# A change to a kernel

A Trainium2 kernel in Tile for eight cores. Each change is traced through the code before it is run; then its result is given, and at the end why.

## The inputs

From the reference program:

~~~python
D_MODEL = 1024
BATCH = 1
SEQ = 512
DEPTH = 1
CHUNK = 64
N_HEADS = 8
HEAD_DIM = 64
D_ATTN = N_HEADS * HEAD_DIM
LEFT_CHUNKS = 8
BAND = (LEFT_CHUNKS + 1) * CHUNK
REL_CLIP = 128
N_REL = 2 * REL_CLIP + 1
D_CONV = D_MODEL // 2
CONV_W = 31
N_BRANCH = 2
D_IN = 2 * D_CONV + 3 * D_ATTN + N_BRANCH * D_MODEL
PEER_HEADS = 8
PEER_NKEYS = 128
PEER_N = PEER_NKEYS * PEER_NKEYS
PEER_DQ = 256
PEER_DH = PEER_DQ // 2
PEER_TOPK = 16
PEER_BLOCK = 128
EPS = 1e-6
NEG_INF = -1e30
kernel_name = 'hybrid_conv_chunkattn_peer_adaln'
_drawn_inputs = setup_float32
def setup_float32(seed: int = 0) -> dict:
    key = jax.random.key(0)
    ks = jax.random.split(key, 24)
    f32 = jnp.float32
    def nrm(k, shape, scale):
        return jax.random.normal(k, shape, f32) * scale
    L, D = DEPTH, D_MODEL
    return {
        'x': nrm(ks[0], (BATCH, SEQ, D), 1.0),
        'c': nrm(ks[1], (BATCH, D), 1.0),
        'w_ada': nrm(ks[2], (L, D, 6 * D), 0.5 * D ** -0.5),
        'b_ada': nrm(ks[3], (L, 6 * D), 0.02),
        'norm1_g': 1.0 + nrm(ks[4], (L, D), 0.1),
        'norm2_g': 1.0 + nrm(ks[5], (L, D), 0.1),
        'w_in': nrm(ks[6], (L, D, D_IN), D ** -0.5),
        'conv_dw': nrm(ks[7], (L, CONV_W, D_CONV), CONV_W ** -0.5),
        'conv_b': nrm(ks[8], (L, D_CONV), 0.02),
        'conv_ln_g': 1.0 + nrm(ks[9], (L, D_CONV), 0.1),
        'conv_ln_b': nrm(ks[10], (L, D_CONV), 0.02),
        'w_conv_out': nrm(ks[11], (L, D_CONV, D), D_CONV ** -0.5),
        'q_norm_g': 1.0 + nrm(ks[12], (L, HEAD_DIM), 0.1),
        'k_norm_g': 1.0 + nrm(ks[13], (L, HEAD_DIM), 0.1),
        'rel_bias': nrm(ks[14], (L, N_HEADS, N_REL), 0.5),
        'w_attn_out': nrm(ks[15], (L, D_ATTN, D), D_ATTN ** -0.5),
        'w_out': nrm(ks[16], (L, D, D), D ** -0.5),
        'peer_wq': nrm(ks[17], (L, D, PEER_HEADS * PEER_DQ), D ** -0.5),
        'peer_keys': nrm(ks[18], (L, PEER_HEADS, 2, PEER_NKEYS, PEER_DH), PEER_DH ** -0.5),
        'peer_u': nrm(ks[19], (L, PEER_N, D), D ** -0.5),
        'peer_v': nrm(ks[20], (L, PEER_N, D), PEER_HEADS ** -0.5),
    }
def setup_float32(seed=0):
    import zlib
    import numpy as np
    out = dict(_drawn_inputs(seed))
    spreads = {}
    factors = {'b_ada': 4.096,
     'norm1_g': 4.14,
     'norm2_g': 2.697,
     'conv_b': 8.0,
     'conv_ln_g': 4.216,
     'conv_ln_b': 23.077,
     'q_norm_g': 8.0,
     'k_norm_g': 8.0,
     'rel_bias': 4.995}
    for name, (base, spread) in spreads.items():
        noise = np.random.default_rng([zlib.crc32(name.encode()), seed]).standard_normal(out[name].shape)
        drawn = base * np.exp(spread * noise) if base else spread * noise
        out[name] = __import__('jax').numpy.asarray(drawn.astype(out[name].dtype))
    for name, factor in factors.items():
        out[name] = (out[name] * factor).astype(out[name].dtype)
    return out
def setup_inputs():
    return {k: jnp.asarray(v).astype(jnp.bfloat16) for k, v in setup_float32(0).items()}
~~~

## The kernel

This version passes the check below. Parts that the changes do not touch are left out, as marked.

~~~python
from concourse import mybir
import concourse.bass as bass
from concourse.masks import make_identity
BF = mybir.dt.bfloat16
F32 = mybir.dt.float32
U32 = mybir.dt.uint32
ALU = mybir.AluOpType
AF = mybir.ActivationFunctionType
AX = mybir.AxisListType
EN = mybir.EngineType
GROUPS = [list(range(8))]
EPS = 1e-6
# ... lines 13 to 19 left out
def kernel(tc, ins, outs):
    nc = tc.nc
    V, S, T, P, Q = nc.vector, nc.scalar, nc.tensor, nc.gpsimd, nc.sync
    def exchange(dst, src, **kw):
        red = "reduce" in kw
        with tc.collective(replica_groups=GROUPS, shared_outs=[dst], shared_ins=[src] if red else [], sems=1) as cc:
            (r,) = cc.sems
            inc = cc.remote_dma_broadcast_einops(dst, src, remote_sem=r, **kw)
            cc.wait_inc(r, inc, acquire=[dst], acquire_for_writing=[src] if red else [])
    def exchanges(*parts):
        with tc.collective(replica_groups=GROUPS, shared_outs=[p[0] for p in parts], sems=len(parts)) as cc:
            incs = []
            for (dst, src, kw), r in zip(parts, cc.sems):
                incs.append((r, cc.remote_dma_broadcast_einops(dst, src, remote_sem=r, **kw), dst))
            for r, inc, dst in incs:
                cc.wait_inc(r, inc, acquire=[dst])
    x, w_in = ins["x"], ins["w_in"]
    with tc.sbuf_pool(name="const", bufs=1) as cst, tc.sbuf_pool(name="big", bufs=1) as big, \
            tc.psum_pool(name="ps", bufs=8) as psp, tc.tile_pool(name="dr", bufs=1, space=bass.MemoryType.DRAM) as drp, \
            tc.manual_schedule(engines={EN.PE, EN.Activation, EN.DVE, EN.SP, EN.Pool}):
        def bank(dt=F32):
            return psp.tile([128, 512] if dt == F32 else [128, 1024], dt, tag="b", name="b")
        wa = big.tile([128, 16384], BF, tag="r1", name="xa")
        xt = wa[:, 6144:10240].rearrange("p (t n) -> p t n", t=4)
        wab = wa[:, 10240:12288].rearrange("p (b n) -> p b n", b=8)
        wqkv = wa[:, 12288:13824].rearrange("p (b n) -> p b n", b=8)
        wgt = wa[:, 13824:15872].rearrange("p (b n) -> p b n", b=8)
        wad = [wa[:, 0:2048].rearrange("p (b n) -> p b n", b=8), wa[:, 2048:6144].rearrange("p (b n) -> p b n", b=8)]
        ust = big.tile([128, 16, 1024], BF, tag="r2", name="ust")
        wy = big.tile([128, 16, 1024], BF, tag="wv", name="wy")
        wco, wao, wot = wy[:, 0:4, :], wy[:, 4:8, :], wy[:, 8:16, :]
        wqh = cst.tile([128, 8, 256], BF, name="wqh")
        keyT = cst.tile([128, 2, 128], BF, name="keyT")
        fr = tc.sbuf_pool(name="front", bufs=1)
# ... lines 54 to 59 stand in the diff
        S.activation(out=dmy[:], in_=epst[:], func=AF.Tanh)
        brows = frp.tile([72, 128], BF, name="brows")
        rows_of = lambda n: ins[n][0, :].rearrange("(b p) -> b p", p=128)
        S.dma_start(out=brows[0:48, :], in_=rows_of("b_ada"))
        S.dma_start(out=brows[48:56, :], in_=rows_of("norm1_g"))
        ident = cst.tile([128, 128], BF, name="ident")
        make_identity(nc, ident[:])
        rb = frp.tile([1, 257], BF, name="rb")
        cw = frp.tile([16, 2, 64], BF, name="cw")
        P.memset(cw[:], 0.0)
        def load_x(t):
            Q.dma_start(out=xt[:, t, :], in_=x[0, 128 * t:128 * t + 128, :])
        def load_ada(h):
            w = 256 + 256 * h
# ... lines 74 to 84 stand in the diff
            Q.dma_start(out=dst, in_=w_in[0, :, bass.ds(pid * n + base, n)].rearrange("(b p) n -> p b n", p=128))
        for j in range(2):
            wcol(wqkv[:, :, 64 * j:64 * j + 64], 1024 + 512 * j, 64)
        qkg = frp.tile([128, 2, 64], BF, name="qkg")
        for j, n in enumerate(("q_norm_g", "k_norm_g")):
            P.dma_start(out=qkg[:, j, :], in_=ins[n][0:1, :].to_broadcast([128, 64]))
        P.dma_start(out=brows[56:64, :], in_=rows_of("norm2_g"))
        P.dma_start(out=brows[64:68, :], in_=rows_of("conv_ln_g"))
        P.dma_start(out=brows[68:72, :], in_=rows_of("conv_ln_b"))
        cbrow = frp.tile([1, 64], BF, name="cbrow")
        xo = frp.tile([64, 1024], BF, name="xo")
# ... lines 96 to 104 stand in the diff
            Q.dma_start(out=mb[:], in_=bass.AP(fap.tensor, fap.offset, [[1, 128], [1, 512]]))
            load_ada(1)
            Q.dma_start(out=cbrow[:], in_=ins["conv_b"][0:1, bass.ds(pid * 64, 64)])
            load_u(0)
            Q.dma_start(out=wao, in_=ins["w_attn_out"][0].rearrange("(b p) n -> p b n", p=128))
            Q.dma_start(out=wco, in_=ins["w_conv_out"][0].rearrange("(b p) n -> p b n", p=128))
# ... lines 111 to 117 stand in the diff
        def loads_b():
            load_u(2)
            Q.dma_start(out=wqh[:], in_=ins["peer_wq"][0, :, bass.ds(pid * 256, 256)].rearrange("(b p) n -> p b n", p=128))
            Q.dma_start(out=kst[:], in_=ins["peer_keys"][0, bass.ds(pid, 1)].rearrange("h z k d -> k (h z) d"))
            load_u(3)
        identf = cst.tile([128, 128], F32, name="identf")
        V.tensor_copy(out=identf[:], in_=ident[:])
        flip = cst.tile([128, 128], BF, name="flip")
        P.memset(flip[:], 0.0)
        P.affine_select(out=flip[:], in_=flip[:], compare_op=ALU.not_equal, fill=1.0, base=-127,
                        pattern=[[1, 128]], channel_multiplier=1)
        onesf = cst.tile([128, 128], F32, name="onesf")
        V.memset(onesf[:], 1.0)
        onesb = cst.tile([128, 128], BF, name="onesb")
        V.memset(onesb[:], 1.0)
        meanb = cst.tile([128, 128], BF, name="meanb")
        V.memset(meanb[:], 1.0 / 1024)
        mhalf = cst.tile([128, 1], F32, name="mhalf")
        V.memset(mhalf[:], -0.5)
        cf = frp.tile([128, 3, 8], F32, name="cf")
        chl = frp.tile([128, 8, 2], BF, name="chl")
        S.activation(out=cf[:, 0, :], in_=ccol[:], func=AF.Tanh, scale=0.5)
        S.activation(out=dmy[:], in_=epst[:], func=AF.Sqrt)
        V.scalar_tensor_tensor(out=cf[:, 1, :], in0=cf[:, 0, :], scalar=1.0, in1=ccol[:], op0=ALU.add, op1=ALU.mult)
        V.tensor_scalar(out=cf[:, 2, :], in0=cf[:, 1, :], scalar1=0.5, scalar2=None, op0=ALU.mult)
        V.tensor_copy(out=chl[:, :, 0], in_=cf[:, 2, :])
        V.tensor_tensor(out=chl[:, :, 1], in0=cf[:, 2, :], in1=chl[:, :, 0], op=ALU.subtract)
        fdr = drp.tile([1, 640], BF, name="fdr")
        mb = frp.tile([128, 512], BF, name="mb")
        frow = frp.tile([1, 640], BF, name="frow")
        def bias_row():
            V.tensor_copy(out=frow[:, 0:384], in_=rb[:, 256:257].to_broadcast([1, 384]))
            pc, pf = bank(BF), bank()
            rc = frp.tile([128, 2], BF, name="rc")
            for k in range(2):
                T.transpose(pc[:, 2 * k:2 * k + 1], rb[:, 128 - 128 * k:256 - 128 * k], ident[0:1, 0:1])
            V.tensor_copy(out=rc[:], in_=pc[:, 0:4].rearrange("p (a b) -> p a b", b=2)[:, :, 0])
            for k in range(2):
                T.matmul(pf[0:1, 128 * k:128 * k + 128], lhsT=rc[:, k:k + 1], rhs=flip[:], start=True, stop=True)
            V.tensor_copy(out=frow[:, 384:640], in_=pf[0:1, 0:256])
        f1 = tc.sbuf_pool(name="f1", bufs=1)
        f1p = f1.__enter__()
        ss = frp.tile([128, 4], F32, name="ss")
        rs = frp.tile([128, 3, 4], F32, name="rs")
        rh = frp.tile([128, 4], BF, name="rh")
# ... lines 163 to 169 stand in the diff
                    S.activation(out=junk[:], in_=xt[:, t, :], func=AF.Square, accum_out=ss[:, t:t + 1])
            r = slice(t0, t1)
            S.activation(out=rs[:, 0, r], in_=ss[:, r], func=AF.Sqrt, scale=1.0 / 1024, bias=epst[:])
            V.reciprocal(out=rs[:, 0, r], in_=rs[:, 0, r])
# ... lines 174 to 179 stand in the diff
        def modcols(h):
            n = 2 + 2 * h
            pm = bank()
            for k in range(n):
                for b in range(8):
                    T.matmul(pm[:, 2 * k:2 * k + 2], lhsT=wad[h][:, b, 128 * k:128 * k + 128], rhs=chl[:, b, :], start=b == 0, stop=b == 7)
            mc = frp.tile([128, n], F32, name="mc%d" % h)
            V.tensor_reduce(out=mc[:], in_=pm[:, 0:2 * n].rearrange("p (k z) -> p k z", z=2), axis=AX.X, op=ALU.add)
            return mc
        xrs = []
        def scaled(b, r):
            if b == len(xrs):
                xrs.append(bank())
# ... lines 193 to 217 stand in the diff
        mod = cst.tile([128, 48], F32, name="mod")
# ... lines 219 to 224 stand in the diff
            copier = [V.tensor_copy, V.tensor_copy, P.tensor_copy, S.copy, V.tensor_copy, P.tensor_copy, S.copy, V.tensor_copy]
            def wide(b):
                h32 = hp.tile([128, 512], F32, name="h32")
                S.activation(out=h32[:], in_=xrs[b][:], func=AF.Identity, scale=a1[:, b:b + 1], bias=mod[:, b:b + 1])
                h32s.append(h32)
            def low(b):
                for t in range(4):
                    T.matmul(pq[t][:, 0:128], lhsT=hls[b][:, 128 * t:128 * t + 128], rhs=wqkv[:, b, 0:128], start=False, stop=b == 7)
            hls = []
            for b in range(4):
                wide(b)
            pq = [bank() for _ in range(4)]
            copier[0](out=hh[:, 0, :], in_=h32s[0][:])
            for b in range(8):
                if b < 7:
                    copier[b + 1](out=hh[:, b + 1, :], in_=h32s[b + 1][:])
                hl = hp.tile([128, 512], BF, name="hl")
                hls.append(hl)
                V.tensor_tensor(out=hl[:], in0=h32s[b][:], in1=hh[:, b, :], op=ALU.subtract)
                for t in range(4):
                    T.matmul(pq[t][:, 0:192], lhsT=hh[:, b, 128 * t:128 * t + 128], rhs=wqkv[:, b, :], start=b == 0, stop=False)
# ... lines 246 to 251 left out
        qk = frp.tile([128, 4, 128], F32, name="qk")
        vv = frp.tile([128, 4, 64], BF, name="vv")
        ssq = frp.tile([128, 8], F32, name="ssq")
# ... lines 255 to 263 left out
        P.tensor_tensor(out=dtap[:], in0=id2[:].unsqueeze(1).to_broadcast([128, 16, 64]),
                        in1=wtap[:].unsqueeze(2).to_broadcast([128, 16, 64]), op=ALU.mult)
        iom = cst.tile([128, 128, 16], BF, name="iom")
        a2 = cst.tile([128, 8], F32, name="a2")
        ga1 = cst.tile([128, 8], F32, name="ga1")
        f2 = tc.sbuf_pool(name="f2", bufs=1, reuse_waits="tile")
        f2p = f2.__enter__()
        pab = [bank() for _ in range(2)]
        for j in (1, 0):
            for b in range(8):
                T.matmul(pab[j][:], lhsT=wab[:, b, 128 * j:128 * j + 128], rhs=hh[:, b, :], start=b == 0, stop=b == 7)
        qk8 = qk[:].rearrange("p t (a d) -> p (t a) d", a=2)
        V.tensor_tensor(out=sq[:, 4:8, :], in0=qk8[:, 4:8, :], in1=qk8[:, 4:8, :], op=ALU.mult)
        V.tensor_reduce(out=ssq[:, 4:8], in_=sq[:, 4:8, :], axis=AX.X, op=ALU.add)
        rq = f2p.tile([128, 4, 2], F32, name="rq")
        S.activation(out=rq[:].rearrange("p t a -> p (t a)"), in_=ssq[:], func=AF.Sqrt, scale=1.0 / 64, bias=epst[:])
        gq = f2p.tile([128, 64], F32, name="gq")
        V.scalar_tensor_tensor(out=gq[:], in0=qkg[:, 0, :], scalar=0.125, in1=qkg[:, 1, :], op0=ALU.mult, op1=ALU.mult)
        V.reciprocal(out=rq[:], in_=rq[:])
        u2 = frp.tile([128, 544], BF, name="u2")
        P.memset(u2[:], 0.0)
        tb = f1p.tile([128, 512], F32, tag="dg", name="tb")
        tb1 = f2p.tile([64, 512], F32, name="tb1")
        ta = f2p.tile([64, 512], F32, name="ta")
        S.activation(out=tb[:], in_=pab[1][:], func=AF.Tanh, scale=0.5)
        S.activation(out=tb1[:], in_=tb[0:64, :], func=AF.Identity, bias=onesf[0:64, 0:1])
        S.copy(out=ta[:], in_=pab[0][0:64, :])
        for t in range(4):
            S.copy(out=vv[:, t, :], in_=pq[t][:, 128:192])
        qn = f2p.tile([128, 2, 4, 64], F32, name="qn")
        hl5 = f2p.tile([128, 4, 5, 64], BF, name="hl5")
        qk4 = qk[:].rearrange("p t (a d) -> p t a d", a=2)
        P.tensor_tensor(out=qn[:, 0], in0=qk4[:, :, 0, :], in1=rq[:, :, 0:1].to_broadcast([128, 4, 64]), op=ALU.mult)
        P.tensor_copy(out=hl5[:, :, 0, :], in_=qn[:, 0])
        P.tensor_tensor(out=hl5[:, :, 1, :], in0=qn[:, 0], in1=hl5[:, :, 0, :], op=ALU.subtract)
        V.tensor_tensor(out=qn[:, 1], in0=qk4[:, :, 1, :], in1=gq[:].unsqueeze(1).to_broadcast([128, 4, 64]), op=ALU.mult)
        V.tensor_tensor(out=qn[:, 1], in0=qn[:, 1], in1=rq[:, :, 1:2].to_broadcast([128, 4, 64]), op=ALU.mult)
        V.tensor_copy(out=hl5[:, :, 2, :], in_=qn[:, 1])
        V.tensor_copy(out=hl5[:, :, 3, :], in_=hl5[:, :, 2, :])
        V.tensor_tensor(out=hl5[:, :, 4, :], in0=qn[:, 1], in1=hl5[:, :, 2, :], op=ALU.subtract)
        V.scalar_tensor_tensor(out=u2[64:128, 29:541], in0=tb[64:128, :], scalar=1.0, in1=pab[0][64:128, :], op0=ALU.add, op1=ALU.mult)
        gs = frp.tile([128, 2, 512], BF, name="gs")
        def gate(j):
            pg = bank()
            for b in range(8):
                T.matmul(pg[:], lhsT=wgt[:, b, 128 * j:128 * j + 128], rhs=hh[:, b, :], start=b == 0, stop=b == 7)
            S.activation(out=gs[:, j, :].rearrange("p (s t k) -> p s t k", s=8, t=4),
                         in_=pg[:].rearrange("p (t s k) -> p s t k", t=4, s=8), func=AF.Tanh, scale=0.5)
        gate(0)
        mc2 = modcols(1)
        modx2 = cst.tile([128, 8, 4], F32, name="modx2")
        P.tensor_tensor(out=u2[0:64, 30:542], in0=tb1[:], in1=ta[:], op=ALU.mult)
        qkT = f2p.tile([128, 3, 512], BF, name="qkT")
        for j in (1, 2, 0):
            w = 64 if j == 2 else 128
            pt = bank(BF)
            for t in range(4):
                T.transpose(pt[0:w, 128 * t:128 * t + 128], hl5[:, t, 2 * j:2 * j + w // 64, :].rearrange("p a d -> p (a d)"), ident[:])
# ... lines 322 to 334 stand in the diff
        pr = wa[:, 0:2048].rearrange("p (t n) -> p t n", t=4)
        st = f2p.tile([128, 4, 3], F32, name="st")
        pcv = bank()
        def conv(t):
            for p in range(16):
                T.matmul(pcv[:, 64 * t:64 * t + 64], lhsT=u2[:, 128 * t + 2 * p:128 * t + 2 * p + 128], rhs=dtap[:, p, :], start=p == 0, stop=False)
            T.matmul(pcv[:, 64 * t:64 * t + 64], lhsT=onesb[0:1, :], rhs=cbrow[:], start=False, stop=True)
        conv(0)
        def score(t):
            n = 128 * t + 128
            psc = bank()
            T.matmul(psc[:, 0:n], lhsT=qkT[:, 0, 128 * t:n], rhs=qkT[:, 1, 0:n], start=True, stop=False)
            T.matmul(psc[:, 0:n], lhsT=qkT[0:64, 0, 128 * t:n], rhs=qkT[0:64, 2, 0:n], start=False, stop=False)
            T.matmul(psc[:, 0:n], lhsT=flip[:], rhs=mb[:, 512 - n:512], start=False, stop=True)
            V.tensor_reduce(out=st[:, t, 0:1], in_=psc[:, 0:n], axis=AX.X, op=ALU.max, negate=True)
            S.activation(out=pr[:, t, 0:n], in_=psc[:, 0:n], func=AF.Exp, bias=st[:, t, 0:1], accum_out=st[:, t, 1:2])
        pT = wa[:, 6144:8192].rearrange("p (t k n) -> p t k n", t=4, k=4)
        def turn(t):
            pt = bank(BF)
            for k in range(t + 1):
                T.transpose(pt[:, 128 * k:128 * k + 128], pr[:, t, 128 * k:128 * k + 128], ident[:])
            V.tensor_copy(out=pT[:, t, 0:t + 1, :], in_=pt[:, 0:128 * t + 128].rearrange("p (k q) -> p k q", q=128))
        for t in range(4):
            score(t)
        conv(1)
        conv(2)
        turn(0)
        turn(1)
        conv(3)
        S.copy(out=send[:, 1], in_=pcv[:, 0:256].rearrange("p (t c) -> p t c", t=4))
        turn(2)
        turn(3)
        po = bank()
        for t in range(4):
            for k in range(t + 1):
                T.matmul(po[:, 64 * t:64 * t + 64], lhsT=pT[:, t, k, :], rhs=vv[:, k, :], start=k == 0, stop=k == t)
# ... lines 371 to 386 stand in the diff
        V.bn_stats(out=bns[:], in_=rc_)
# ... lines 388 to 423 stand in the diff
        V.tensor_tensor(out=vz[:], in0=pz[:, 0:256].rearrange("p (j l) -> p j l", j=4), in1=lnb(0), op=ALU.mult)
        V.tensor_tensor(out=vz[:], in0=vz[:], in1=lnb(1), op=ALU.add)
# ... lines 426 to 433 stand in the diff
        m1 = f2p.tile([128, 8, 64], F32, name="m1")
        m2 = f2p.tile([128, 8, 64], F32, name="m2")
        mg = f2p.tile([128, 8, 64], BF, name="mg")
        v8 = lambda t: t[:, 0:512].rearrange("p (d l) -> p d l", d=8)
# ... lines 438 to 444 stand in the diff
                T.matmul(pw[d // 4][:, 64 * (d % 4):64 * (d % 4) + 64], lhsT=wot[:, j, 128 * d:128 * d + 128], rhs=mg[:, j, :], start=j == 0, stop=j == 7)
        x1T = cst.tile([128, 8, 64], F32, name="x1T")
        bch = lambda t, n: t[:, 4 * n:4 * n + 4].unsqueeze(2).to_broadcast([128, 4, 64])
        s1 = f2p.tile([128, 8, 64], BF, name="s1")
        for n in range(2):
            h = slice(4 * n, 4 * n + 4)
# ... lines 451 to 457 stand in the diff
        for n in range(2):
            V.tensor_tensor(out=m2[:, 4 * n:4 * n + 4], in0=x1T[:, 4 * n:4 * n + 4], in1=bch(a2, n), op=ALU.mult)
        x1p = f2p.tile([128, 8, 4, 32], F32, name="x1p")
        P.memset(x1p[:], 0.0)
# ... lines 462 to 467 stand in the diff
        for n in range(2):
            h = slice(4 * n, 4 * n + 4)
            V.tensor_tensor(out=m1[:, h], in0=m2[:, h], in1=r2[:].unsqueeze(1).to_broadcast([128, 4, 64]), op=ALU.mult)
            V.tensor_tensor(out=h2[:, h], in0=m1[:, h], in1=mod[:, 24 + 4 * n:28 + 4 * n].unsqueeze(2).to_broadcast([128, 4, 64]), op=ALU.add)
# ... lines 472 to 484 stand in the diff
            for j in range(4):
                T.transpose(px[:, 128 * j:128 * j + 128], x1p[:, 4 * n + j].rearrange("p t k -> p (t k)"), identf[:])
            S.copy(out=x1k[:, 512 * n:512 * n + 512], in_=px[:])
        S.activation(out=dmy[:], in_=epst[:], func=AF.Gelu)
        f2.__exit__(None, None, None)
        fr.__exit__(None, None, None)
        with tc.sbuf_pool(name="ex", bufs=1, reuse_waits="tile") as ex, tc.sbuf_pool(name="lp", bufs=1, reuse_waits="tile") as lp:
            vt = big.tile([128, 16, 1024], BF, tag="wv", name="vt")
            P.tensor_copy(out=vt[0:1, 0, 0:1], in_=h2a[0:1, 0, 0, 0, 0:1])
            for i in range(0, 16, 4):
                Q.dma_start(out=vt[:, i:i + 4, :],
                            in_=ins["peer_v"][0, 128 * i:128 * i + 512, :].rearrange("(i j) d -> j i d", j=128))
            h2t = [h2a[:, b // 4, :, b % 4, :].rearrange("p r (t k) -> p t r k", t=4) for b in range(8)]
            qT = ex.tile([128, 2, 512], BF, name="qT")
            for z in range(2):
                pqq = bank()
                for b in range(8):
                    T.matmul(pqq[:], lhsT=wqh[:, b, 128 * z:128 * z + 128], rhs=h2t[b], start=b == 0, stop=b == 7)
                (S.copy if z else V.tensor_copy)(out=qT[:, z, :], in_=pqq[:])
            psc = []
            for g in range(2):
                ps = bank()
                for t in (2 * g, 2 * g + 1):
                    for z in range(2):
                        c = 256 * (t % 2) + 128 * z
                        T.matmul(ps[:, c:c + 128], lhsT=qT[:, z, 128 * t:128 * t + 128], rhs=keyT[:, z, :], start=True, stop=True)
                psc.append(ps)
# ... lines 512 to 515 left out
            def act(i):
                pa = bank()
                for b in range(8):
                    T.matmul(pa[:], lhsT=ut[:, b, i, :], rhs=h2t[b], start=b == 0, stop=b == 7)
                S.activation(out=A[:, i, :], in_=pa[:], func=AF.Gelu)
# ... lines 521 to 524 left out
            for a0, na, nb in rows:
                for q in range(na):
                    P.memset(stm[:, a0 + q, :], float(pos + nb * q))
                    P.memset(dsm[:, a0 + q, :], float(pos + nb * q - last))
                    last = pos + nb * q
                pos += na * nb
            def route(tiles, mid):
                nt = len(tiles)
                m = 2 * nt
                sv = lp.tile([128, m, 16], F32, name="sv")
                si = lp.tile([128, m, 16], U32, name="si")
                ws_ = [lp.tile([128, 128], F32, name="wk%d" % j, bufs=1) for j in range(m)]
# ... lines 537 to 548 left out
                cand = lp.tile([128, nt, 50], F32, name="cand")
                pos = 0
                for a0, na, nb in rows:
                    n = na * nb
                    V.tensor_tensor(out=cand[:, :, pos:pos + n].rearrange("p h (a b) -> p h a b", b=nb),
                                    in0=sv4[:, :, 0, a0:a0 + na].unsqueeze(3).to_broadcast([128, nt, na, nb]),
# ... lines 555 to 620 left out
            def onehots(t, lt, c):
                oi, oj = oh[:, t % 2, 0], oh[:, t % 2, 1]
                mid = lambda q: lt[:, q, 16 * c:16 * c + 16].unsqueeze(1).to_broadcast([128, 128, 16])
                V.tensor_tensor(out=oj, in0=iom[:], in1=mid(1), op=ALU.is_equal)
                V.tensor_tensor(out=oi, in0=iom[:], in1=mid(0), op=ALU.is_equal)
                V.tensor_tensor(out=oi, in0=oi, in1=mid(2), op=ALU.mult)
            def spread(t):
                oi, oj = oh[:, t % 2, 0], oh[:, t % 2, 1]
                for g in range(4):
                    pw = bank()
                    for q in range(4):
                        k = 4 * g + q
                        T.matmul(pw[:, 128 * q:128 * q + 128], lhsT=oj[:, :, k], rhs=oi[:, :, k], start=True, stop=True)
                    S.copy(out=xw[:, 0, t, :, :, 4 * g:4 * g + 4], in_=pw[:].rearrange("p (t c i) -> p c i t", t=4, c=8))
                f = lambda a: a.rearrange("p r i l -> p r (i l)")
                exchange(f(xw[:, 1, t]), f(xw[:, 0, t]), rearrange="R p S f -> S p R f")
            def gated(t):
                av = A[:, :, 128 * t:128 * t + 128].rearrange("p i (r k) -> p i r k", r=8)
                V.tensor_tensor(out=av, in0=av, in1=xw[:, 1, t].rearrange("p r i k -> p i r k"), op=ALU.mult)
            red = ex.tile([128, 1024], BF, name="red")
            fib = ex.tile([128, 1024], BF, name="fib")
            own = lambda a, t: a[32 * t:32 * t + 16, :]
            def down(t, n):
                acc = bank()
                for i in range(16):
                    T.matmul(acc[:], lhsT=A[:, i, 128 * t:128 * t + 128], rhs=vt[:, i, 512 * n:512 * n + 512], start=i == 0, stop=i == 15)
                return acc
            def reduced(t, accs, cols):
                part = lp.tile([128, 1024], BF, name="part", bufs=2)
                for c, acc in zip(cols, accs):
                    V.tensor_tensor(out=part[:, c:c + 512], in0=acc[:], in1=ga2[:, c:c + 512], op=ALU.mult)
                c = slice(cols[0], cols[-1] + 512)
                exchange(own(red, t)[:, c], part[:, c], reduce="R (S k) d -> S k d", op=ALU.add)
            def final(t, c0=0, c1=1024):
                c = slice(c0, c1)
                V.tensor_tensor(out=own(fib, t)[:, c], in0=own(red, t)[:, c], in1=own(x1k, t)[:, c], op=ALU.add)
                ev = every[32 * t:32 * t + 16, :, c]
                exchange(ev, own(fib, t)[:, c], repeat="R p f -> S p R f")
                Q.dma_start(out=outs[0][0, 128 * t:128 * t + 128, c].rearrange("(r k) d -> k r d", r=8), in_=ev)
            nxt = iter(range(16))
            acts = lambda n: [act(next(nxt)) for _ in range(n)]
# ... lines 662 to 665 left out
            every = big.tile([128, 8, 1024], BF, tag="ut", name="every")
# ... lines 667 to 674 left out
            onehots(2, lt, 2)
            spread(2)
            a01 = down(0, 1)
            gated(1)
            onehots(3, lt, 3)
            a10 = down(1, 0)
            reduced(0, [a00, a01], [0, 512])
            spread(3)
            a11 = down(1, 1)
            gated(2)
            final(0)
            a20 = down(2, 0)
            reduced(1, [a10, a11], [0, 512])
            a21 = down(2, 1)
            gated(3)
            final(1)
            b0 = down(3, 0)
# ... lines 692 to 698 stand in the diff
~~~

## The check

Each version is built for the chip and then run in the instruction-level simulator with its race detector on. The run must end, and the outputs must be finite and agree with the reference within bounds. A version can fail by a data race, a semaphore race, a deadlock, NaN or inf, wrong values, a read of memory that it has not written, or a refusal by the build. The simulator fills memory that was never written with NaN and refuses most reads of bytes that still belong to an earlier tile. Tile gives a tile its slot at its first write; tiles of one tag take their slots in the order in which the code first writes them, while other ready work may be reordered; a deadlock over slots is found when the kernel is built. The race detector takes semaphore waits and drains, with what follows from them, as order. Queue order serves between TensorE's matmuls and transposes, except in the row-tile case below; on another engine it does not order a compute instruction's write after an earlier compute instruction's read, whatever the distance. It also counts as data races, when nothing orders them, two engines on one PSUM bank and 32-partition quadrant, reads included; two matmuls from different row tiles of one tiling mode into one bank and quadrant; and two Pool instructions in which different Q7 cores both read or both write the same 16 partitions, the cores being counted from each operand's start partition. A wait on an engine's compute instruction covers its earlier compute instructions. Most reads of SBUF or PSUM bytes last written under another tensor's name are refused, padding included.

## Change 1, to the kernel above

~~~diff
--- before.py
+++ after.py
@@ -54,6 +54,7 @@
         frp = fr.__enter__()
         ccol = frp.tile([128, 8], BF, name="ccol")
         S.dma_start(out=ccol[:], in_=ins["c"][0, :].rearrange("(p b) -> p b", b=8))
+        S.dma_start(out=xt[:, 2, :], in_=x[0, 256:384, :])
         epst = cst.tile([128, 1], F32, name="epst")
         V.memset(epst[:], EPS)
         dmy = cst.tile([128, 1], F32, name="dmy")
@@ -74,11 +75,10 @@
             Q.dma_start(out=wad[h], in_=ins["w_ada"][0, :, bass.ds(pid * w + 2048 * h, w)].rearrange("(p b) n -> p b n", b=8))
         load_x(0)
         load_x(1)
-        load_x(2)
         pid = nc.sync.partition_id()
-        Q.dma_start(out=rb[:], in_=ins["rel_bias"][0, bass.ds(pid, 1), :])
         load_ada(0)
         load_x(3)
+        Q.dma_start(out=rb[:], in_=ins["rel_bias"][0, bass.ds(pid, 1), :])
         Q.dma_start(out=cw[0:15, :, :], in_=ins["conv_dw"][0, 0:30, bass.ds(pid * 64, 64)].rearrange("(a b) c -> a b c", b=2))
         Q.dma_start(out=cw[15:16, 0, :], in_=ins["conv_dw"][0, 30:31, bass.ds(pid * 64, 64)])
         def wcol(dst, base, n):
@@ -96,9 +96,9 @@
         kst = frp.tile([128, 2, 128], BF, name="kst")
         def loads_a():
             wcol(wqkv[:, :, 128:192], 2048, 64)
-            Q.dma_start(out=fdr[:], in_=frow[:])
             for j in range(4):
                 wcol(wab[:, :, 64 * j:64 * j + 64], 512 * (j // 2), 64)
+            Q.dma_start(out=fdr[:], in_=frow[:])
             for j in range(2):
                 wcol(wgt[:, :, 128 * j:128 * j + 128], 2560 + 1024 * j, 128)
             fap = fdr[:]
@@ -111,7 +111,6 @@
             for t in range(4):
                 Q.dma_start(out=xo[16 * t:16 * t + 16, :], in_=x[0, bass.ds(pid * 16 + 128 * t, 16), :])
             Q.dma_start(out=wot, in_=ins["w_out"][0].rearrange("(b p) n -> p b n", p=128))
-            load_u(1)
         def load_u(g):
             Q.dma_start(out=ust[:, 4 * g:4 * g + 4, :],
                         in_=ins["peer_u"][0, 512 * g:512 * g + 512, :].rearrange("(i j) d -> j i d", j=128))
@@ -163,7 +162,6 @@
         junk = f1p.tile([128, 1024], BF, tag="rsb", name="junk")
         dg = f1p.tile([128, 4, 2, 128], BF, tag="dg", name="dg")
         V.scalar_tensor_tensor(out=wa[:, 2048:3072], in0=xt[:, 1, :], scalar=1.0, in1=xt[:, 1, :], op0=ALU.mult, op1=ALU.mult, accum_out=ss[:, 1:2])
-        bias_row()
         def rms(t0, t1):
             for t in range(t0, t1):
                 if t != 1:
@@ -174,6 +172,7 @@
             V.tensor_copy(out=rh[:, r], in_=rs[:, 0, r])
             V.tensor_copy(out=rs[:, 1, r], in_=rh[:, r])
             V.tensor_tensor(out=rs[:, 2, r], in0=rs[:, 0, r], in1=rs[:, 1, r], op=ALU.subtract)
+        def diag(t0, t1):
             for t in range(t0, t1):
                 for z in range(2):
                     V.tensor_scalar(out=dg[:, t, z, :], in0=ident[:], scalar1=rs[:, 1 + z, t:t + 1], scalar2=None, op0=ALU.mult)
@@ -193,25 +192,25 @@
             for t in r:
                 for z in range(2):
                     T.matmul(xrs[b][:, 128 * t:128 * t + 128], lhsT=xt[:, t, 128 * b:128 * b + 128], rhs=dg[:, t, z, :], start=z == 0, stop=z == 1)
+        pt = bank(BF)
+        T.transpose(pt[:, 0:72], brows[:], ident[0:72, 0:72])
+        bc = cst.tile([128, 72], F32, name="bc")
+        V.tensor_copy(out=bc[:], in_=pt[:, 0:72])
         rms(0, 3)
+        diag(0, 1)
         mc = modcols(0)
         modx = cst.tile([128, 8, 2], F32, name="modx")
         exchange(modx[:], mc[:], repeat="R p f -> S p R f")
         V.tensor_copy(out=wqkv[0:1, 0, 128:129], in_=mc[0:1, 0:1])
         loads_a()
+        diag(1, 3)
         for b in range(4):
             scaled(b, range(3))
         rms(3, 4)
-        pt = bank(BF)
-        T.transpose(pt[:, 0:72], brows[:], ident[0:72, 0:72])
-        bc = cst.tile([128, 72], F32, name="bc")
-        V.tensor_copy(out=bc[:], in_=pt[:, 0:72])
+        diag(3, 4)
+        bias_row()
         for b in range(4):
             scaled(b, range(3, 4))
-        pt = bank(BF)
-        T.transpose(pt[:, 0:16], cw[:].rearrange("a b c -> a (b c)"), ident[0:16, 0:16])
-        wtap = frp.tile([128, 16], F32, name="wtap")
-        V.tensor_scalar(out=wtap[:], in0=pt[:, 0:16], scalar1=0.5, scalar2=None, op0=ALU.mult)
         id2 = frp.tile([128, 64], BF, name="id2")
         P.tensor_tensor(out=id2[:], in0=ident[:, 0:64], in1=ident[:, 64:128], op=ALU.add)
         dtap = frp.tile([128, 16, 64], BF, name="dtap")
@@ -219,6 +218,10 @@
         V.tensor_tensor(out=mod[:, 0:16], in0=modx[:].rearrange("p r f -> p (r f)"), in1=bc[:, 0:16], op=ALU.add)
         a1 = cst.tile([128, 8], F32, name="a1")
         V.scalar_tensor_tensor(out=a1[:], in0=mod[:, 8:16], scalar=1.0, in1=bc[:, 48:56], op0=ALU.add, op1=ALU.mult)
+        pt = bank(BF)
+        T.transpose(pt[:, 0:16], cw[:].rearrange("a b c -> a (b c)"), ident[0:16, 0:16])
+        wtap = frp.tile([128, 16], F32, name="wtap")
+        V.tensor_scalar(out=wtap[:], in0=pt[:, 0:16], scalar1=0.5, scalar2=None, op0=ALU.mult)
         hh = f1p.tile([128, 8, 512], BF, name="hh")
         with tc.sbuf_pool(name="hp", bufs=5) as hp:
             h32s = []
@@ -322,13 +325,15 @@
             (S.copy if j == 2 else V.tensor_copy)(out=qkT[0:w, j, :], in_=pt[0:w, 0:512])
         ut = big.tile([128, 8, 16, 128], BF, tag="ut", name="ut")
         ublk = iter(range(16))
-        def utr(*engines):
-            for e in engines:
-                i = next(ublk)
-                pu = bank(BF)
-                for b in range(8):
-                    T.transpose(pu[:, 128 * b:128 * b + 128], ust[:, i, 128 * b:128 * b + 128], ident[:])
-                (V.tensor_copy if e == "v" else S.copy)(out=ut[:, :, i, :], in_=pu[:].rearrange("p (b e) -> p b e", b=8))
+        def turned():
+            i = next(ublk)
+            pu = bank(BF)
+            for b in range(8):
+                T.transpose(pu[:, 128 * b:128 * b + 128], ust[:, i, 128 * b:128 * b + 128], ident[:])
+            return i, pu
+        def settle(p, e):
+            i, pu = p
+            (V.tensor_copy if e == "v" else S.copy)(out=ut[:, :, i, :], in_=pu[:].rearrange("p (b e) -> p b e", b=8))
         gr = frp.tile([128, 8, 2, 64], BF, name="gr")
         send = frp.tile([128, 2, 4, 64], BF, name="send")
         recv = frp.tile([64, 2, 8, 64], BF, name="recv")
@@ -371,16 +376,20 @@
         V.reciprocal(out=st[:, :, 2], in_=st[:, :, 1])
         V.tensor_tensor(out=send[:, 0], in0=po[:, 0:256].rearrange("p (t c) -> p t c", t=4),
                         in1=st[:, :, 2:3].to_broadcast([128, 4, 64]), op=ALU.mult)
-        a2a = {"rearrange": "R (S k) t c -> S (t k) R c"}
-        exchanges((modx2[:], mc2[:], {"repeat": "R p f -> S p R f"}), (recv[:, 1], send[:, 1], a2a), (recv[:, 0], send[:, 0], a2a))
         gate(1)
+        both = tc.collective(replica_groups=GROUPS, shared_outs=[modx2[:], recv[:, 1], recv[:, 0], gr[:]], sems=4)
+        cc = both.__enter__()
+        a2a = "R (S k) t c -> S (t k) R c"
+        incs = [cc.remote_dma_broadcast_einops(modx2[:], mc2[:], remote_sem=cc.sems[0], repeat="R p f -> S p R f")]
+        for z in (1, 0):
+            incs.append(cc.remote_dma_broadcast_einops(recv[:, z], send[:, z], remote_sem=cc.sems[2 - z], rearrange=a2a))
+        P.tensor_copy(out=ust[0:1, 4, 0:1], in_=send[0:1, 0, 0, 0:1])
+        load_u(1)
+        cc.wait_inc(cc.sems[1], incs[1], acquire=[recv[:, 1]])
         f2.__exit__(None, None, None)
         f1.__exit__(None, None, None)
         f2 = tc.sbuf_pool(name="f3", bufs=1, reuse_waits="tile")
         f2p = f2.__enter__()
-        V.tensor_tensor(out=mod[:, 16:48], in0=modx2[:].rearrange("p r f -> p (r f)"), in1=bc[:, 16:48], op=ALU.add)
-        V.scalar_tensor_tensor(out=a2[:], in0=mod[:, 32:40], scalar=1.0, in1=bc[:, 56:64], op0=ALU.add, op1=ALU.mult)
-        V.tensor_scalar(out=ga1[:], in0=mod[:, 16:24], scalar1=0.5, scalar2=None, op0=ALU.mult)
         bns = f2p.tile([64, 6], F32, name="bns")
         mv = f2p.tile([64, 4], F32, name="mv")
         rc_, ra_ = recv[:, 1].rearrange("p r c -> p (r c)"), recv[:, 0].rearrange("p r c -> p (r c)")
@@ -388,36 +397,31 @@
         V.bn_aggr(out=mv[:, 0:2], in_=bns[:])
         P.tensor_scalar(out=mv[:, 2:3], in0=mv[:, 1:2], scalar1=EPS, scalar2=None, op0=ALU.add)
         P.tensor_tensor(out=mv[:, 3:4], in0=mv[:, 2:3], in1=mhalf[0:64, :], op=ALU.pow)
-        exchange(gr[:], gs[:], rearrange="R p g (S l) -> S p R g l")
-        V.tensor_copy(out=ust[0:1, 8, 0:1], in_=gs[0:1, 1, 0:1])
+        cc.wait_inc(cc.sems[0], incs[0], acquire=[modx2[:]])
+        cc.wait_inc(cc.sems[2], incs[2], acquire=[recv[:, 0]])
+        inc = cc.remote_dma_broadcast_einops(gr[:], gs[:], remote_sem=cc.sems[3], rearrange="R p g (S l) -> S p R g l")
+        P.tensor_copy(out=ust[0:1, 8, 0:1], in_=gs[0:1, 1, 0:1])
         loads_b()
+        cc.wait_inc(cc.sems[3], inc, acquire=[gr[:]])
+        both.__exit__(None, None, None)
+        zc = f2p.tile([64, 512], BF, name="zc")
         pa = bank(BF)
         for j in range(4):
             T.transpose(pa[:, 64 * j:64 * j + 64], ra_[:, 128 * j:128 * j + 128], ident[0:64, 0:64])
         aT = f2p.tile([128, 4, 64], BF, name="aT")
-        V.tensor_copy(out=aT[:], in_=pa[:, 0:256].rearrange("p (j l) -> p j l", j=4))
-        ga2 = cst.tile([128, 1024], F32, name="ga2")
-        for n in range(2):
-            pg = bank()
-            for j in range(4):
-                dga = f2p.tile([128, 128], F32, name="dga%d" % j)
-                V.tensor_scalar(out=dga[:], in0=identf[:], scalar1=mod[:, 40 + 4 * n + j:41 + 4 * n + j], scalar2=None, op0=ALU.mult)
-                T.matmul(pg[:, 128 * j:128 * j + 128], lhsT=onesf[:], rhs=dga[:], start=True, stop=True)
-            S.copy(out=ga2[:, 512 * n:512 * n + 512], in_=pg[:])
-        xoT = cst.tile([128, 8, 64], F32, name="xoT")
-        pt = bank(BF)
-        for b in range(8):
-            T.transpose(pt[:, 64 * b:64 * b + 64], xo[:, 128 * b:128 * b + 128], ident[0:64, 0:64])
-        S.copy(out=xoT[:], in_=pt[:, 0:512].rearrange("p (b l) -> p b l", b=8))
+        S.copy(out=aT[:], in_=pa[:, 0:256].rearrange("p (j l) -> p j l", j=4))
+        V.tensor_scalar(out=zc[:], in0=rc_, scalar1=mv[:, 0:1], scalar2=mv[:, 3:4], op0=ALU.subtract, op1=ALU.mult)
         pya, pyc = bank(), bank()
         for d in range(8):
             for j in range(4):
                 T.matmul(pya[:, 64 * d:64 * d + 64], lhsT=wao[:, j, 128 * d:128 * d + 128], rhs=aT[:, j, :], start=j == 0, stop=j == 3)
-        zc = f2p.tile([64, 512], BF, name="zc")
-        V.tensor_scalar(out=zc[:], in0=rc_, scalar1=mv[:, 0:1], scalar2=mv[:, 3:4], op0=ALU.subtract, op1=ALU.mult)
         pz = bank(BF)
         for j in range(4):
             T.transpose(pz[:, 64 * j:64 * j + 64], zc[:, 128 * j:128 * j + 128], ident[0:64, 0:64])
+        pt = bank(BF)
+        for b in range(8):
+            T.transpose(pt[:, 64 * b:64 * b + 64], xo[:, 128 * b:128 * b + 128], ident[0:64, 0:64])
+        pus = [turned() for _ in range(2)]
         lnb = lambda z: bc[:, 64 + 4 * z:68 + 4 * z].unsqueeze(2).to_broadcast([128, 4, 64])
         tz = f2p.tile([128, 4, 64], F32, name="tz")
         vz = f2p.tile([128, 4, 64], F32, name="vz")
@@ -426,8 +430,6 @@
         S.activation(out=tz[:], in_=vz[:], func=AF.Tanh, scale=0.5)
         yT = f2p.tile([128, 4, 64], BF, name="yT")
         V.scalar_tensor_tensor(out=yT[:], in0=tz[:], scalar=1.0, in1=vz[:], op0=ALU.add, op1=ALU.mult)
-        S.activation(out=dmy[:], in_=epst[:], func=AF.Sqrt)
-        utr("s")
         for d in range(8):
             for j in range(4):
                 T.matmul(pyc[:, 64 * d:64 * d + 64], lhsT=wco[:, j, 128 * d:128 * d + 128], rhs=yT[:, j, :], start=j == 0, stop=j == 3)
@@ -438,7 +440,24 @@
         V.scalar_tensor_tensor(out=m2[:], in0=gr[:, :, 1, :], scalar=1.0, in1=v8(pya), op0=ALU.add, op1=ALU.mult)
         V.scalar_tensor_tensor(out=m1[:], in0=gr[:, :, 0, :], scalar=1.0, in1=v8(pyc), op0=ALU.add, op1=ALU.mult)
         V.scalar_tensor_tensor(out=mg[:], in0=m1[:], scalar=0.5, in1=m2[:], op0=ALU.mult, op1=ALU.add)
-        utr("s", "s")
+        settle(pus.pop(0), "s")
+        S.activation(out=dmy[:], in_=epst[:], func=AF.Sqrt)
+        xoT = cst.tile([128, 8, 64], F32, name="xoT")
+        S.copy(out=xoT[:], in_=pt[:, 0:512].rearrange("p (b l) -> p b l", b=8))
+        settle(pus.pop(0), "s")
+        pus = [turned() for _ in range(2)]
+        settle(pus.pop(0), "s")
+        V.tensor_tensor(out=mod[:, 16:48], in0=modx2[:].rearrange("p r f -> p (r f)"), in1=bc[:, 16:48], op=ALU.add)
+        V.scalar_tensor_tensor(out=a2[:], in0=mod[:, 32:40], scalar=1.0, in1=bc[:, 56:64], op0=ALU.add, op1=ALU.mult)
+        V.tensor_scalar(out=ga1[:], in0=mod[:, 16:24], scalar1=0.5, scalar2=None, op0=ALU.mult)
+        gah = f2p.tile([128, 8], BF, name="gah")
+        gal = f2p.tile([128, 8], F32, name="gal")
+        V.tensor_copy(out=gah[:], in_=mod[:, 40:48])
+        V.tensor_tensor(out=gal[:], in0=mod[:, 40:48], in1=gah[:], op=ALU.subtract)
+        dga = f2p.tile([128, 2, 8, 128], BF, name="dga")
+        for z, g in enumerate((gah, gal)):
+            P.tensor_tensor(out=dga[:, z], in0=ident[:].unsqueeze(1).to_broadcast([128, 8, 128]),
+                            in1=g[:].unsqueeze(2).to_broadcast([128, 8, 128]), op=ALU.mult)
         pw = [bank(), bank()]
         for d in range(8):
             for j in range(8):
@@ -451,7 +470,7 @@
             V.tensor_tensor(out=m1[:, h], in0=pw[n][:, 0:256].rearrange("p (d l) -> p d l", d=4), in1=bch(ga1, n), op=ALU.mult)
             V.tensor_tensor(out=x1T[:, h], in0=m1[:, h], in1=xoT[:, h], op=ALU.add)
             S.activation(out=s1[:, h], in_=x1T[:, h], func=AF.Square)
-        utr("s", "s")
+        pus += [turned() for _ in range(2)]
         pss = bank()
         for d in range(8):
             T.matmul(pss[:, 0:64], lhsT=meanb[:], rhs=s1[:, d, :], start=d == 0, stop=d == 7)
@@ -462,6 +481,8 @@
         P.tensor_copy(out=x1p[:, :, :, 0:16], in_=x1T[:].rearrange("p d (t k) -> p d t k", t=4))
         r2 = f2p.tile([128, 64], F32, name="r2")
         S.activation(out=r2[:], in_=pss[:, 0:64], func=AF.Sqrt, bias=epst[:])
+        while pus:
+            settle(pus.pop(0), "s")
         V.reciprocal(out=r2[:], in_=r2[:])
         h2 = cst.tile([128, 8, 64], BF, name="h2")
         h2a = cst.tile([128, 2, 8, 4, 64], BF, name="h2a")
@@ -472,13 +493,24 @@
         exchanges(*[(h2a[:, n].rearrange("p r b l -> p r (b l)"), h2[:, 4 * n:4 * n + 4].rearrange("p b l -> p (b l)"),
                      {"repeat": "R p f -> S p R f"}) for n in range(2)])
         P.iota(iom[:], pattern=[[1, 128], [0, 16]], base=0, channel_multiplier=0, allow_small_or_imprecise_dtypes=True)
+        ga2 = cst.tile([128, 1024], F32, name="ga2")
+        for n in range(2):
+            pg = bank()
+            for z in range(2):
+                T.matmul(pg[:], lhsT=onesb[:], rhs=dga[:, z, 4 * n:4 * n + 4, :].rearrange("p a b -> p (a b)"), start=z == 0, stop=z == 1)
+            S.copy(out=ga2[:, 512 * n:512 * n + 512], in_=pg[:])
         pk = bank(BF)
         for j in range(2):
             T.transpose(pk[:, 128 * j:128 * j + 128], kst[:, j, :], ident[:])
         V.tensor_copy(out=keyT[:], in_=pk[:, 0:256].rearrange("p (a b) -> p a b", a=2))
-        rest = 16 - next(ublk)
-        ublk = iter(range(16 - rest, 16))
-        utr(*("vs" * 8)[:rest])
+        for e in "vsvsvsvsvsvs":
+            i = next(ublk, None)
+            if i is None:
+                break
+            pu = bank(BF)
+            for b in range(8):
+                T.transpose(pu[:, 128 * b:128 * b + 128], ust[:, i, 128 * b:128 * b + 128], ident[:])
+            settle((i, pu), e)
         x1k = cst.tile([128, 1024], F32, name="x1k")
         for n in range(2):
             px = bank()
@@ -692,7 +724,29 @@
             reduced(2, [a20, a21], [0, 512])
             b1 = down(3, 1)
             final(2)
-            reduced(3, [b0], [0])
-            reduced(3, [b1], [512])
-            final(3, 0, 512)
-            final(3, 512, 1024)
+            part = lp.tile([128, 1024], BF, name="part", bufs=2)
+            halves = [slice(0, 512), slice(512, 1024)]
+            ev = [every[96:112, :, c] for c in halves]
+            rd, fb, xk = ([own(a, 3)[:, c] for c in halves] for a in (red, fib, x1k))
+            pp = [part[:, c] for c in halves]
+            V.tensor_tensor(out=pp[0], in0=b0[:], in1=ga2[:, 0:512], op=ALU.mult)
+            with tc.collective(replica_groups=GROUPS, shared_outs=rd + ev, shared_ins=pp, sems=4) as cc:
+                def scatter(n):
+                    return cc.remote_dma_broadcast_einops(rd[n], pp[n], remote_sem=cc.sems[n], reduce="R (S k) d -> S k d", op=ALU.add)
+                def gather(n):
+                    return cc.remote_dma_broadcast_einops(ev[n], fb[n], remote_sem=cc.sems[2 + n], repeat="R p f -> S p R f")
+                def store(n):
+                    Q.dma_start(out=outs[0][0, 384:512, halves[n]].rearrange("(r k) d -> k r d", r=8), in_=ev[n])
+                inc = scatter(0)
+                cc.wait_inc(cc.sems[0], inc, acquire=[rd[0]], acquire_for_writing=[pp[0]])
+                V.tensor_tensor(out=fb[0], in0=rd[0], in1=xk[0], op=ALU.add)
+                V.tensor_tensor(out=pp[1], in0=b1[:], in1=ga2[:, 512:1024], op=ALU.mult)
+                inc0 = gather(0)
+                inc = scatter(1)
+                cc.wait_inc(cc.sems[2], inc0, acquire=[ev[0]])
+                store(0)
+                cc.wait_inc(cc.sems[1], inc, acquire=[rd[1]], acquire_for_writing=[pp[1]])
+                V.tensor_tensor(out=fb[1], in0=rd[1], in1=xk[1], op=ALU.add)
+                inc1 = gather(1)
+                cc.wait_inc(cc.sems[3], inc1, acquire=[ev[1]])
+                store(1)
~~~

### Trace

1. Hunks in the diff's order.
 - `xt[:, 2, :]` is loaded on the Activation queue instead of by `load_x(2)`.
 - The `rb` load moves after `load_ada(0)` and `load_x(3)`.
 - Inside `loads_a`, the DMA `fdr` from `frow` moves behind the `wab` loads, and `load_u(1)` leaves its end.
 - `bias_row()` leaves the place before `rms`. The loop building `dg` becomes `diag`.
 - The `brows` transpose and `bc` move before `rms(0, 3)`. `bias_row()` now stands after `diag(3, 4)`, and the `wtap` transpose moves behind `a1`.
 - `utr` becomes `turned`/`settle`, each `turned` holding a PSUM bank of tag `b`.
 - Three exchanges and the `gr` exchange merge into the collective `both` with 4 semaphores; `load_u(1)` follows a Pool write to `ust[0:1, 4, 0:1]`.
 - The `zc`, `aT`, `xoT`, `ga2`, `mod` and `a2` work is reordered; `dga` becomes bf16 [128, 2, 8, 128].
 - The last tile's reduce and gather run in one collective with 4 semaphores.

2. `xt[:, 2, :]` is `wa[:, 8192:9216]`. The Activation DMA writes 128 rows of 1024 bf16 there, from `x[0, 256:384, :]`. `wa` is created before `fr` opens, so the name exists. `rms(0, 3)` reads t = 2 afterwards, so the bytes have a writer ahead of their reader in the code. Closed.

3. Does `rb` still precede its reader? The load is written after `load_x(3)`; `bias_row` reads `rb[:, 256:257]` and 128-wide slices, and is called far later. The first write precedes the first read.

4. Who writes `frow`, and when? Its tile is made by `frow = frp.tile([1, 640], BF, name="frow")`, which writes nothing. The writes are the two in `bias_row`: `V.tensor_copy(out=frow[:, 0:384], ...)` and `V.tensor_copy(out=frow[:, 384:640], in_=pf[0:1, 0:256])`. The reader is `Q.dma_start(out=fdr[:], in_=frow[:])` inside `loads_a`.
 In the old order `bias_row()` was called right after the `scalar_tensor_tensor` into `wa[:, 2048:3072]`, before `rms(0, 3)`, hence before `loads_a()`.
 In the new order the calls run: `rms(0, 3)`, `diag(0, 1)`, `modcols(0)`, `exchange`, `V.tensor_copy(out=wqkv...)`, `loads_a()`, `diag(1, 3)`, `scaled` for b = 0..3, `rms(3, 4)`, `diag(3, 4)`, `bias_row()`.
 So the DMA of all 640 elements is recorded while no instruction has written any of `frow`.

5. Could the move within `loads_a` rescue it? The line moves behind four `wcol` calls on `wab`, but it still executes during the Python call `loads_a()`, which finishes before `bias_row()` is called. Issuing some DMAs ahead gives delay on the SP queue, not a dependency on a later-traced write. Tile tracks reads after writes from the order in which instructions are traced; here it sees a read first and then a write after that read. The later copy, if anything, is made to follow the DMA. Nor does any other printed line write `frow`.
 The consequence runs on: `mb` is loaded from `fdr`, and `score` adds `flip` times `mb`. The simulator's fill of never-written memory is NaN, and a read of unwritten bytes is what the check refuses, so the DMA itself is met before the scores. Since `frow` gets a slot only at its first write, the read may even come up while the kernel is built; its nature is the same.

6. `diag(0, 1)` writes `dg[:, 0]` from `rs[:, 1:3, 0]`, all filled by `rms(0, 3)`; `diag(1, 3)` fills t = 1, 2 before `scaled(b, range(3))`; `diag(3, 4)` fills t = 3 before `scaled(b, range(3, 4))`. The first, middle and last trips are covered.

7. Are PSUM slots short? From `pa` on, eight rotating banks serve `pa`, `pya`, `pyc`, `pz`, `pt`, and two `turned`; that is seven. The second pair takes the eighth and `pa`'s, whose reader `aT` is already written. The two `pw` banks take `pya` and `pyc`, read by `m2` and `m1` before. The third pair takes `pz` and `pt`, read by `vz` and `xoT`; `pss` takes the first `turned` bank, settled. No cycle shows.

8. Blocks of `ublk`: 2 + 2 + 2 = 6 are taken before the loop, leaving 10; the string has 12 letters, and `next(ublk, None)` breaks after ten. All 16 of `ut` are written. Blocks 0 to 3 come from `load_u(0)` and 4 to 5 from `load_u(1)`, both issued earlier.

9. The collective `both`: indices 1, 2, 0 of `incs` and `cc.sems` match: `modx2` uses semaphore 0, `recv[:, 1]` uses 1, `recv[:, 0]` uses 2, and `gr` uses 3. Each is awaited once with its own increment: `recv[:, 1]` before `bn_stats`, `modx2` before the `mod` sum, `recv[:, 0]` before the `ra_` transposes and `gr` before the `gr` readers. `gate(1)` writes `gs` before the send.

10. `ga2` now multiplies `onesb` by bf16 `dga`, high plus low, with `start` at z = 0 and `stop` at z = 1 over 512 columns, one bank. Pool writes `dga` from SBUF operands only, so the bar on GpSimd touching PSUM, which the Trainium skill states, is kept. `dga` takes 4096 bytes against 2048 before, a small growth.

11. The tail: `scatter(0)` is awaited before `fb[0]` is formed; `gather(0)` follows that add, and `store(0)` follows the wait on semaphore 2. The second half repeats this with semaphores 1 and 3. Each semaphore has one increment stream.

12. Weighing: the `frow` read before any write is certain on every schedule, because it lies in the traced order itself, and it comes early in the run. Nothing else examined competes with it. The forecast is a refused read of never-written memory at the `fdr` DMA, with NaN through `mb` as the form it would take if the read were let through.

Verdict before the run: it reads memory that it has not written, or goes out of bounds (chance of passing: 6 in 100).

### Result

The version read memory that it had not written, or went out of bounds.

~~~text
concourse.bass_interp.WorkerFailure: Worker process crashed during simulation: 1 (exit code 1), 2 (exit code 1), 3 (exit code 1), 4 (exit code 1), 5 (exit code 1), 6 (exit code 1), 7 (exit code 1), 8 (exit code 1)
Worker 1 raised RuntimeError: Attempt to read data for sbuf tensor frow_178 (id: 31) accessed memory that's uninitialized
(The other workers' errors are in this exception's `raised`, and on stderr.)
~~~

## Trying a fix

Step 4 found the refused read: `frow_178` in the message is `frow`, read by the `fdr` DMA inside `loads_a()` while `bias_row()` came later. A repair must put both `frow` writes before that call; moving `bias_row()` there keeps every DMA's place. Likely the same slip in the tail: peers pull `pp[1]`, written only after its collective opened.

~~~diff
--- before.py
+++ after.py
@@ -203,4 +203,5 @@
         exchange(modx[:], mc[:], repeat="R p f -> S p R f")
         V.tensor_copy(out=wqkv[0:1, 0, 128:129], in_=mc[0:1, 0:1])
+        bias_row()
         loads_a()
         diag(1, 3)
@@ -209,5 +210,4 @@
         rms(3, 4)
         diag(3, 4)
-        bias_row()
         for b in range(4):
             scaled(b, range(3, 4))
@@ -731,4 +731,5 @@
             pp = [part[:, c] for c in halves]
             V.tensor_tensor(out=pp[0], in0=b0[:], in1=ga2[:, 0:512], op=ALU.mult)
+            V.tensor_tensor(out=pp[1], in0=b1[:], in1=ga2[:, 512:1024], op=ALU.mult)
             with tc.collective(replica_groups=GROUPS, shared_outs=rd + ev, shared_ins=pp, sems=4) as cc:
                 def scatter(n):
@@ -741,5 +742,4 @@
                 cc.wait_inc(cc.sems[0], inc, acquire=[rd[0]], acquire_for_writing=[pp[0]])
                 V.tensor_tensor(out=fb[0], in0=rd[0], in1=xk[0], op=ALU.add)
-                V.tensor_tensor(out=pp[1], in0=b1[:], in1=ga2[:, 512:1024], op=ALU.mult)
                 inc0 = gather(0)
                 inc = scatter(1)
~~~

Both copies into `frow` now precede the DMA, and `rb` is loaded before them, so all 640 elements are written. `pc` and `pf` take banks before the four of `xrs`, and only two banks precede them, so eight suffice. Both halves of `part` are ready before the last collective opens. The risk left is a fault in the merged collective `both`, or in the tail, that the early stop hid. Chance of passing: 72 in 100.

The patched version passed the check.

The run confirms that `frow` is now written before the `fdr` DMA (not run on a chip). That hunk cures the fault, but gives up running `bias_row()` after `diag(3, 4)`. Taking the `fdr` and `mb` DMAs out of `loads_a` and placing them behind it would keep that (not run), so the try's claim that a repair must put both writes before the `loads_a()` call is too strict: they need only come before the DMA. The `pp[1]` move was not tested alone, so the slip that the try called likely is not proven; the move gives up forming `pp[1]` inside the collective.

## Why change 1 failed

The rule is that a read must be traced after its write: dependencies follow the recorded order, so an earlier-recorded read waits for no later writer. It comes from the code's order and the run. Before the change, `bias_row()` stood ahead of `loads_a()`, which protected the same DMA line. A chip would be harmed too: the DMA would take stale SBUF bytes into `fdr`, then `mb`, which `score` adds to the scores (not run).

The trace in hindsight. The forecast was right. Steps 4 and 5 decided it, by listing the calls and finding `bias_row()` behind `loads_a()`. The message settles step 5's doubt over where the read surfaces: the workers raised it during simulation, not the build.

Step 7 is false in its slot order. `pyc` is made beside `pya` but first written only after the first two `turned` banks, and a tile gets its slot at its first write. On the step's own rotation of eight, the `pw` banks therefore follow `pya` and `pz`, the third pair follows `pt` and the first `turned` bank, and `pss` follows the second `turned` bank. Each of those is read earlier in the code, so the finding of no cycle stands, and the patched version, which leaves these lines alone, built and passed.

To carry over. When a change moves a helper call that fills a tile, list every function that reads the tile and compare the order of the calls, not of the definitions; a load wrapped in a function such as `loads_a` reads when it is called.
